# A change to a kernel

A Trainium2 kernel in raw Bass. Each change is traced through the code before it is run; then its result is given, and at the end why.

## The inputs

From the reference program:

~~~python
D_MODEL = 1024
BATCH = 1
SEQ = 512
DEPTH = 1
CHUNK = 64
EPS = 1e-6
NEG = -1e30
SWA_HEADS = 8
SWA_KV_HEADS = 2
SWA_HEAD_DIM = 64
SWA_WINDOW = 128
SWA_WINDOW_CHUNKS = SWA_WINDOW // CHUNK
MLA_HEADS = 8
MLA_Q_RANK = 256
MLA_KV_RANK = 128
MLA_NOPE_DIM = 64
MLA_ROPE_DIM = 32
MLA_V_DIM = 64
MLA_Q_BLOCK = 128
ROPE_THETA = 10000.0
SWA_Q_COLS = SWA_HEADS * SWA_HEAD_DIM
SWA_KV_COLS = SWA_KV_HEADS * SWA_HEAD_DIM
IN_COLS = SWA_Q_COLS + 2 * SWA_KV_COLS + MLA_Q_RANK + MLA_KV_RANK + MLA_ROPE_DIM
D_MIX = SWA_HEADS * SWA_HEAD_DIM + MLA_HEADS * MLA_V_DIM
PEER_HEADS = 8
PEER_N_KEYS = 128
PEER_N_EXPERTS = PEER_N_KEYS * PEER_N_KEYS
PEER_KEY_DIM = 128
PEER_TOPK = 16
PEER_TOKEN_BLOCK = 128
kernel_name = "hybrid_swa_mla_peer_adaln_block"
_drawn_inputs = setup_inputs
def setup_inputs(seed: int = 0) -> dict:
    key = jax.random.key(seed)
    ks = jax.random.split(key, 24)
    f32 = jnp.float32
    L = DEPTH
    def nrm(k, shape, scale):
        return jax.random.normal(k, shape, f32) * scale
    def gain(k, shape):
        return 1.0 + 0.05 * jax.random.normal(k, shape, f32)
    x = jax.random.normal(ks[0], (BATCH, SEQ, D_MODEL), f32)
    c = jax.random.normal(ks[1], (BATCH, D_MODEL), f32)
    positions = (jnp.arange(SEQ, dtype=jnp.int32)[None, :]
                 + jax.random.randint(ks[2], (BATCH, 1), 0, 1024, dtype=jnp.int32))
    return {
        'x': x,
        'c': c,
        'positions': positions,
        'w_ada': nrm(ks[3], (L, D_MODEL, 6 * D_MODEL), 0.5 * D_MODEL ** -0.5),
        'b_ada': nrm(ks[4], (L, 6 * D_MODEL), 0.02),
        'norm1_g': gain(ks[5], (L, D_MODEL)),
        'norm2_g': gain(ks[6], (L, D_MODEL)),
        'w_in': nrm(ks[7], (L, D_MODEL, IN_COLS), D_MODEL ** -0.5),
        'swa_q_norm': gain(ks[8], (L, SWA_HEAD_DIM)),
        'swa_k_norm': gain(ks[9], (L, SWA_HEAD_DIM)),
        'swa_sinks': nrm(ks[10], (L, SWA_HEADS), 1.0),
        'mla_q_a_norm': gain(ks[11], (L, MLA_Q_RANK)),
        'mla_kv_a_norm': gain(ks[12], (L, MLA_KV_RANK)),
        'mla_w_uq': nrm(ks[13], (L, MLA_Q_RANK, MLA_HEADS * (MLA_NOPE_DIM + MLA_ROPE_DIM)), MLA_Q_RANK ** -0.5),
        'mla_w_ukv': nrm(ks[14], (L, MLA_KV_RANK, MLA_HEADS * (MLA_NOPE_DIM + MLA_V_DIM)), MLA_KV_RANK ** -0.5),
        'mla_q_norm': gain(ks[15], (L, MLA_NOPE_DIM + MLA_ROPE_DIM)),
        'mla_k_norm': gain(ks[16], (L, MLA_NOPE_DIM + MLA_ROPE_DIM)),
        'w_out': nrm(ks[17], (L, D_MIX, D_MODEL), D_MIX ** -0.5),
        'peer_w_query': nrm(ks[18], (L, D_MODEL, PEER_HEADS * PEER_KEY_DIM), D_MODEL ** -0.5),
        'peer_sub_keys': nrm(ks[19], (L, PEER_HEADS, 2, PEER_N_KEYS, PEER_KEY_DIM // 2), (PEER_KEY_DIM // 2) ** -0.5),
        'peer_u': nrm(ks[20], (L, PEER_N_EXPERTS, D_MODEL), D_MODEL ** -0.5),
        'peer_v': nrm(ks[21], (L, PEER_N_EXPERTS, D_MODEL), PEER_HEADS ** -0.5),
    }
def setup_inputs(seed=0):
    import zlib
    import numpy as np
    out = dict(_drawn_inputs(seed))
    spreads = {}
    factors = {'norm1_g': 4.591,
     'swa_q_norm': 6.842,
     'swa_k_norm': 7.026,
     'mla_q_a_norm': 8.0,
     'mla_kv_a_norm': 4.289,
     'mla_q_norm': 8.0,
     'mla_k_norm': 8.0,
     'norm2_g': 5.47}
    for name, (base, spread) in spreads.items():
        noise = np.random.default_rng([zlib.crc32(name.encode()), seed]).standard_normal(out[name].shape)
        drawn = base * np.exp(spread * noise) if base else spread * noise
        out[name] = __import__('jax').numpy.asarray(drawn.astype(out[name].dtype))
    for name, factor in factors.items():
        out[name] = (out[name] * factor).astype(out[name].dtype)
    return out
~~~

## The kernel

This version passes the check below. Parts that the changes do not touch are left out, as marked.

~~~python
import concourse.bass as bass
from concourse import mybir
from concourse.alu_op_type import AluOpType as ALU
from contextlib import ExitStack
F32 = mybir.dt.float32
F32R = mybir.dt.float32r
I32 = mybir.dt.int32
U32 = mybir.dt.uint32
ACT = mybir.ActivationFunctionType
X = mybir.AxisListType.X
P = 128
D = 1024
T = 512
KD = D // P
TT = T // P
# ... lines 16 to 29 left out
PH, NK, KTOP, PD = 8, 128, 16, 64
NT = NK
# ... lines 32 to 45 stand in the diff
PW = 260
PI2_A, PI2_B, PI2_C = 6.28125, 0.0019350051879882812, 3.019916050e-07
# ... lines 48 to 50 left out
def build(nc, xT, c, positions, position_cols, w_ada, b_ada, norm1_g, norm2_g, w_in, swa_q_norm, swa_k_norm,
# ... lines 52 to 54 left out
    with ctx:
        def sem(name):
            return ctx.enter_context(nc.semaphore(name))
        BASE = 16512
        END = 229344
        def region(start, entries):
            out, at = [], start
            for name, shape, dt in entries:
                size = 4
                for s in shape[1:]:
                    size *= s
                out.append(nc.alloc_sbuf_tensor_at(name, shape, dt, offset=at))
                at += (size + 31) // 32 * 32
            assert at <= END, (name, at - END)
            return out, at
        (res, ident, ones, iota, cT, b_cols, ada, g1, g2, gs, eps, spent, rms2), at0 = region(BASE, [
            ("res", [P, KD, T], F32),
            ("ident", [P, P], F32), ("ones", [P, P], F32), ("iota", [P, P], F32),
            ("cT", [P, KD], F32), ("b_cols", [P, 6 * KD], F32), ("ada", [P, 6 * KD], F32),
            ("g1", [P, KD], F32), ("g2", [P, KD], F32), ("gs", [P, KD], F32), ("eps", [P, 1], F32), ("spent", [P, 3], F32), ("rms2", [P, TT], F32)])
        ring, at1 = region(at0, [(f"ring{i}", [P, KD, CH], F32) for i in range(3)])
        (hT,), at2 = region(at1, [("hT", [P, KD, T], F32)])
        (oT,), _ = region(at1, [("oT", [P, KD, T], F32)])
        (m_late,), _ = region(at0, [("m_late", [P, 2, 2 * MH, QK], F32)])
        (wlo0, whi0, wlo2), _ = region(at0, [("wlo0", [P, KD, CH], F32R), ("whi0", [P, KD, CH], F32R), ("wlo2", [P, KD, CH], F32R)])
        (oTlo,), _ = region(at1, [("oTlo", [P, KD, T], F32R)])
# ... lines 81 to 104 left out
        ang = kvm_flat[:, 1024:1024 + TT * 32].rearrange("p (t s f) -> p t s f", t=TT, s=2)
        turns = kvm_flat[:, 1280:1280 + TT * 32].rearrange("p (t s f) -> p t s f", t=TT, s=2)
# ... lines 107 to 113 stand in the diff
        (y_more,), _ = region(at2, [("y_more", [P, D], F32)])
        (h2T,), at_h = region(at3, [("h2T", [P, KD, T], F32)])
        (skT, rstd2), at_h = region(at_h, [("skT", [P, PH, NK], F32), ("rstd2", [P, T], F32)])
        (whi1,), _ = region(at_h, [("whi1", [P, KD, CH], F32R)])
        (oThi,), _ = region(at2, [("oThi", [P, KD, T], F32R)])
        (sout0, sout1), at_h = region(at_h, [("sout0", [P, 2 * PH, NK], F32), ("sout1", [P, 2 * PH, NK], F32)])
        (sout2,), _ = region(at0, [("sout2", [P, 2 * PH, NK], F32)])
        sout = (None, sout1, sout0, sout2)
        (accs_late,), at_a = region(at_h, [("accs_late", [P, 2, CH], F32)])
        (s, sv, six, ab, best, bi, bia, qr, IJW, eW, eS), at_t = region(at3, [
            ("s", [P, 2 * PH, NK], F32), ("sv", [P, 2, PH, KTOP], F32), ("six", [P, 2, PH, KTOP], U32),
# ... lines 125 to 131 stand in the diff
        assert at_q <= at_t
        (wS, E, Ef, E2, wg, aa, cc, spread), at_t = region(at_t, [
            ("wS", [P, P], F32), ("E", [P, SLOTS], U32), ("Ef", [P, SLOTS], F32), ("E2", [P, SU - SLOTS], U32),
# ... lines 135 to 137 left out
        raw, at4 = region(at4, [(f"raw{b}", [P, D], F32) for b in range(3)])
        hi, at4 = region(at4, [(f"hi{b}", [P, D], F32R) for b in range(3)])
        lo, at4 = region(at4, [(f"lo{b}", [P, D], F32R) for b in range(3)])
        act_out, at4 = region(at4, [(f"act_out{b}", [P, TD], F32) for b in range(2)])
        rows, at4 = region(at4, [(f"rows{b}", [P, D], F32) for b in range(3)])
        row_res, _ = region(BASE, [(f"row_res{b}", [P, D], F32) for b in range(4)])
        x_part = rows[0]
# ... lines 145 to 156 stand in the diff
        sixf = ps[:, 1, 0:2 * SLOTS].rearrange("p (a h k) -> p a h k", a=2, h=PH)
# ... lines 158 to 164 stand in the diff
        keys = nc.dram_tensor("keys", (TT, P, 2 * PH * NK), F32).ap()
# ... lines 166 to 244 left out
        w_ready = sem("w_ready")
        oh_used = sem("oh_used")
        g_sb = sem("g_sb")
        g_out = sem("g_out")
# ... lines 249 to 254 left out
        x_cols = sem("x_cols")
        x_tok_ready = sem("x_tok_ready")
        e_ready = sem("e_ready")
# ... lines 258 to 263 stand in the diff
        row_in = [sem(f"row_in{b}") for b in range(NROWS)]
        row_used = sem("row_used")
        aa_gelu = sem("aa_gelu")
        cc_ready = sem("cc_ready")
# ... lines 268 to 273 stand in the diff
        a_out = [sem(f"a_out{b}") for b in range(2)]
        gate_in = [sem(f"gate_in{b}") for b in range(2)]
        act_back = [sem(f"act_back{b}") for b in range(4)]
        c_mul = sem("c_mul")
        c_hi = sem("c_hi")
        c_lo = sem("c_lo")
# ... lines 280 to 339 left out
            return slice(half * HT, (half + 1) * HT)
# ... lines 341 to 373 stand in the diff
            return of[:, :, ND * P:T]
        def gathered_more(of):
            return of[:, :, TD:ND * P].unsqueeze(3).to_broadcast([P, KD, XT, XR])
        block = ctx.enter_context(nc.Block())
        @block.sync
        def _(sp):
            def load_chunk(n):
# ... lines 381 to 383 left out
                _, w, j, cols = chunks[n]
# ... lines 385 to 397 left out
            sp.wait_ge(mix_ps, NMIX)
# ... lines 399 to 405 stand in the diff
                sp.dma_start(raw[m % 3][:], src).then_inc(t_in[m % 3], 16)
# ... lines 407 to 415 left out
            for p in range(1, TT):
# ... lines 417 to 433 stand in the diff
                    if m == (6 if p == 1 else build_at[p - 1] + 3):
                        sp.wait_ge(s_free, p)
                        sp.wait_ge(s_out[p], 16)
                        sp.dma_start(s[:].rearrange("p a n -> p (a n)"), keys[p]).then_inc(s_in, 16)
# ... lines 438 to 453 stand in the diff
            for n in range(NT):
# ... lines 455 to 459 left out
            sp.wait_ge(row_used, 2 * SU - 5)
            sp.dma_start(res[:, KD // 2:KD, :], x1[:, KD // 2:KD, :]).then_inc(x1_in[0], 16)
            sp.wait_ge(row_used, 2 * SU)
# ... lines 463 to 468 left out
        def _(pool):
# ... lines 470 to 477 left out
            def sum_squares(out, squares, ready, done, count):
                for k in range(1, count):
                    pool.wait_ge(ready, k + 1)
                    if k > 1:
                        pool.wait_ge(done, k - 1)
                    nc.gpsimd.tensor_tensor(out, squares[:, 0, :] if k == 1 else out, squares[:, k, :], ALU.add).then_inc(done, 1)
# ... lines 484 to 493 left out
            def low_u(m):
                pool.wait_ge(t_hi, m + 1)
                nc.gpsimd.tensor_tensor(lo[m % 3][:], raw[m % 3][:], hi[m % 3][:].bitcast(F32), ALU.subtract).then_inc(u_lo, 1)
            def gather(g):
# ... lines 498 to 505 left out
                table, slot_ = (u_rows, g) if g < SU else (v_rows, g - SU)
                at = E[:, slot_:slot_ + 1] if slot_ < SLOTS else E2[:, slot_ - SLOTS:slot_ - SLOTS + 1]
                nc.gpsimd.indirect_dma_start(rows[g % NROWS], None, table,
# ... lines 509 to 515 stand in the diff
                    g += 1
            while g < 2 * SU:
# ... lines 518 to 520 left out
        def _(act):
            steps = [0]
            def settled(ins):
                steps[0] += 1
                ins.then_inc(act_step, 1)
                act.wait_ge(act_step, steps[0])
            act.sem_inc(gelu_done, 1)
            act.sem_inc(g_sb, 2)
# ... lines 529 to 549 left out
            nc.scalar.activation(rstd1, ps[:, 6, :], ACT.Sqrt, bias=eps[:], scale=1.0 / D).then_inc(sd1, 1)
            for j in direct:
                act.wait_ge(ada_row, direct.index(j) + 1)
                nc.scalar.activation(ada_rows(j)[:, 0:row_cols(j)], row_ps(j)[:, 0:row_cols(j)], ACT.Copy).then_inc(ada_row_sb, 1)
# ... lines 554 to 561 left out
            def copy_z(n, tt):
# ... lines 563 to 569 left out
                nc.scalar.activation(dst, src, ACT.Copy).then_inc(z_sb, 1)
# ... lines 571 to 591 left out
            for tt in range(TT):
                act.wait_ge(zt_ps, tt + 1)
                nc.scalar.activation(kcT[:, :, tt * P:(tt + 1) * P], ps[:, tt, :].rearrange("p (g t) -> p g t", g=4),
                                     ACT.Copy).then_inc(zt_sb, 1)
            def copy_projections(tt):
# ... lines 597 to 599 left out
                nc.scalar.activation(mq[:, 512:768], ps[:, 1, 0:256], ACT.Copy).then_inc(up_sb, 1)
                act.wait_ge(up_ps, 2 * tt + 2)
                nc.scalar.activation(kvm[:, tt, :], ps[:, 2:4, :].rearrange("p a b -> p (a b)"), ACT.Copy).then_inc(up_sb, 1)
# ... lines 603 to 615 left out
            def copy_queries(tt):
                act.wait_ge(zq_ps, tt + 1)
                nc.scalar.activation(qTs[:, :, tt * P:(tt + 1) * P], ps[:, tt, :].rearrange("p (g t) -> p g t", g=SG),
                                     ACT.Copy).then_inc(zq_sb, 1)
# ... lines 620 to 660 left out
            def exponentials(u):
                kind, b, _, _ = units[u]
# ... lines 663 to 674 left out
            def copy_pt(u):
                kind, b, _, _ = units[u]
# ... lines 677 to 680 left out
                nc.scalar.activation(pt[:, u % 3, slots_, :], ps[:, 4 + u % 2, :].rearrange("p (s q) -> p s q", q=P)[:, slots_, :],
                                     ACT.Copy).then_inc(pt_sb, 1)
# ... lines 683 to 689 left out
            for u in range(NU):
# ... lines 691 to 702 left out
                if 24 <= u < 24 + KD // 2:
                    nc.scalar.activation(oThi[:, u - 24, :], oT[:, u - 24, :], ACT.Copy).then_inc(o_hi, 1)
            def high_w(key):
                n = place[key]
                act.wait_ge(chunk_in[slot[n][0]], 16 * (slot[n][1] + 1))
                nc.scalar.activation(parts[key][0][:], chunk(n), ACT.Copy).then_inc(w_hi, 1)
            act.wait_ge(o_sb, NU)
            for k in range(KD // 2, KD):
                nc.scalar.activation(oThi[:, k, :], oT[:, k, :], ACT.Copy).then_inc(o_hi, 1)
# ... lines 712 to 723 left out
            def root_half(half):
                act.wait_ge(ms2, half + 1)
                cols = slice(2 * half, 2 * half + 2)
                nc.scalar.activation(rms2[:, cols], ps[:, 5, cols], ACT.Sqrt, bias=eps[:], scale=1.0 / D).then_inc(sd2, 1)
# ... lines 728 to 743 left out
            def high(m):
# ... lines 745 to 749 left out
                nc.scalar.activation(hi[m % 3][:], raw[m % 3][:], ACT.Copy).then_inc(t_hi, 1)
            for h in range(PH):
                act.wait_ge(qp_ps, h + 1)
                nc.scalar.activation(qpT[:, h, :], ps[:, h % 4, :], ACT.Copy).then_inc(qp_sb, 1)
# ... lines 754 to 769 left out
            def gelu(n):
                act.wait_ge(a_ps, n + 1)
                act.wait_ge(a_out[n % 2], 16 * (n // 2 + 1))
# ... lines 773 to 791 stand in the diff
                nc.scalar.activation(eW[:], eW[:], ACT.Exp).then_inc(best_exp, 1)
            def high_c(n):
# ... lines 794 to 820 stand in the diff
                    if n == search_at[p] + (9 if p == 0 else 14):
                        weights(p)
            high_c(2)
# ... lines 824 to 829 stand in the diff
        def _(pe):
# ... lines 831 to 833 left out
            def modulation(j):
                order = prepared.index(j)
                pe.wait_ge(acc_done, order + 1)
                for q in range(CH // P):
                    col = j * (CH // P) + q
# ... lines 839 to 859 left out
            pe.sem_inc(oh_used, 2)
# ... lines 861 to 971 left out
            def transposes(u):
                kind, b, _, _ = units[u]
# ... lines 974 to 982 left out
            def values(u):
                kind, b, sub, j0 = units[u]
                pe.wait_ge(pt_sb, u + 1)
                if u >= 2:
                    pe.wait_ge(o_sb, u - 1)
                tiles = key_tiles(kind, b)
                for slot, j, _, kb in pt_slots(kind, b):
                    half = j
                    v = z[:, kb, Z_V + half * SD:Z_V + (half + 1) * SD]
                    last = nc.tensor.matmul(ps[64 * half:64 * half + 64, out_bank(u), 0:P], v, pt[:, u % 3, slot, :],
                                            start=(kb == tiles[0]), stop=(kb == tiles[-1]))
                last.then_inc(o_ps, 1)
# ... lines 995 to 1029 left out
            def product4(key, hi_of, lo_of, hi_ready, lo_ready, w_count, done):
# ... lines 1031 to 1039 left out
                for j in range(4):
                    for k in range(KD):
                        last = nc.tensor.matmul(ps[:, j, :], wlo[:, k, j * P:(j + 1) * P], hi_of(k), start=False, stop=(k == KD - 1))
                    last.then_inc(done, 1)
# ... lines 1044 to 1115 left out
            for h in range(4, PH):
# ... lines 1117 to 1119 left out
                product(ps[:, h % 4, :], ("query", 1), (h % 4) * P, lambda k: h2hi[:, k, :], lambda k: h2lo[:, k, :]).then_inc(qp_ps, 1)
                if h in (4, 6):
                    modulation({4: 10, 6: 11}[h])
            pe.wait_ge(qp_ps, PH)
# ... lines 1124 to 1143 left out
            def turn_tokens(part, done):
                pe.wait_ge(x_cols, done)
                if done == 1:
                    pe.wait_ge(s_copied, TT)
                else:
                    pe.wait_ge(row_used, SLOTS)
                for k in range(KD):
                    cols = slice(k * P, (k + 1) * P)
# ... lines 1152 to 1158 stand in the diff
                    cols = slice(k * P, (k + 1) * P)
                    nc.tensor.matmul(out, hi[n % 3][:, cols], dense(h2hi, k), start=(k == 0), stop=False)
# ... lines 1161 to 1168 stand in the diff
                for t in range(HB):
                    last = nc.tensor.matmul(ps[:, 2 + half, t * P:(t + 1) * P], ohJ[half][:, t, :], ohW[half][:, t, :],
                                            start=True, stop=True)
                last.then_inc(oh_used, 1)
            def turn_slots(p):
                pe.wait_ge(ijw_ready, p)
                for f in range(3):
                    last = nc.tensor.transpose(ps[:, 6, f * P:(f + 1) * P], IJW[:, f, :, :], ident[:])
# ... lines 1177 to 1193 stand in the diff
                pe.wait_ge(v_lo, n + 1)
                pe.wait_ge(c_lo, n + 1)
                if n == 0:
                    pe.wait_ge(g_sb, NGROUPS + 2)
                for d in (1, 2, 3, 6, 7, 4, 5, 0) if n == 0 else range(KD):
                    if n == 0 and d == 7:
                        pe.wait_ge(gelu_done, NT + 1)
                    if n == 0 and d == 4:
                        pe.wait_ge(row_used, SU)
# ... lines 1203 to 1213 left out
            pe.wait_ge(c_lo, NT)
            for d in D_LAST:
# ... lines 1216 to 1222 left out
                if d == D_LAST[0]:
                    pe.wait_ge(row_used, 2 * SU)
                    pe.wait_ge(spread_ready, 1)
                nc.tensor.transpose(ps[:, d, ND * P:T], y_tok[:, cols], ident[:])
                nc.tensor.matmul(ps[:, d, TD:ND * P], y_more[:, cols], spread[:], start=True, stop=True).then_inc(y_ps, 1)
        @block.vector
        def _(dve):
            steps = [0]
            def settled(ins):
                steps[0] += 1
                ins.then_inc(dve_step, 1)
                dve.wait_ge(dve_step, steps[0])
            tt_ = nc.vector.tensor_tensor
# ... lines 1236 to 1328 left out
            nc.vector.tensor_scalar(rz[:, :, SH:10], ss[:, :, SH:10], 1.0 / SD, EPS, ALU.mult, ALU.add).then_inc(z_var, 1)
# ... lines 1330 to 1340 left out
            def sum_queries(tt):
                dve.wait_ge(zq_stat, tt + 1)
                nc.vector.tensor_reduce(ss[:, tt, 0:SH], zsq_q.rearrange("p (h d) -> p h d", d=SD), X, ALU.add).then_inc(zq_summed, 1)
# ... lines 1344 to 1395 left out
            def bias_and_max(u):
# ... lines 1397 to 1409 left out
                else:
                    settled(nc.vector.memset(ps[0:64, u % 3, b * P + 64:(b + 1) * P], NEG))
                    nc.vector.tensor_reduce(nm[:, u % 4, 0:1], ps[:, u % 3, 0:nk], X, ALU.max, negate=True).then_inc(biased, 1)
            def scale_probs(u):
                kind, b, _, _ = units[u]
# ... lines 1415 to 1443 left out
            def low_w(key, count):
                dve.wait_ge(w_hi, count)
                whi, wlo = parts[key]
                tt_(wlo[:], chunk(place[key]), whi[:].bitcast(F32), ALU.subtract).then_inc(w_split, 1)
# ... lines 1448 to 1451 left out
            for k in range(KD):
                dve.wait_ge(o_hi, k + 1)
                tt_(oTlo[:, k, :], oT[:, k, :], oThi[:, k, :].bitcast(F32), ALU.subtract).then_inc(o_split, 1)
# ... lines 1455 to 1457 left out
            for m in range(KD - 2):
                dve.wait_ge(mix_ps, m + 1)
                nc.vector.scalar_tensor_tensor(out=res[:, m, :], in0=ps[:, m % 4, :], scalar=ada[:, 2 * KD + m:2 * KD + m + 1],
                                               in1=res[:, m, :], op0=ALU.mult, op1=ALU.add).then_inc(x1_ready, 1)
                if m == 4:
                    modulate(7)
            def add_mix(i):
                m, half, bank = LAST_MIX[i]
                dve.wait_ge(mix_ps, KD - 2 + i + 1)
                nc.vector.scalar_tensor_tensor(out=res[:, m, half_of(half)], in0=ps[:, bank, half_of(half)],
                                               scalar=ada[:, 2 * KD + m:2 * KD + m + 1],
                                               in1=res[:, m, half_of(half)], op0=ALU.mult, op1=ALU.add).then_inc(x1_ready, 1)
            def low_w_half(key, count, half):
                dve.wait_ge(w_hi, count)
# ... lines 1472 to 1484 left out
            def low_h2(half, k):
                dve.wait_ge(h2_hi, half * KD + k + 1)
                nc.vector.scalar_tensor_tensor(out=h2lo[:, k, half_of(half)], in0=h2T[:, k, half_of(half)],
                                               scalar=ada[:, 3 * KD + k:3 * KD + k + 1],
                                               in1=h2hi[:, k, half_of(half)].bitcast(F32), op0=ALU.add, op1=ALU.subtract).then_inc(h2_split, 1)
# ... lines 1490 to 1534 left out
            def row_dot(g):
                if g == SLOTS:
                    dve.wait_ge(x_tok_ready, 2)
                dve.wait_ge(row_in[g % NROWS], 16 * (g // NROWS + 1))
                row = rows[g % NROWS]
                nc.vector.scalar_tensor_tensor(out=row, in0=row, scalar=1.0, in1=x_tok, op0=ALU.mult, op1=ALU.mult,
                                               accum_out=aa[:, g:g + 1]).then_inc(row_used, 1)
            def search(p, pause):
# ... lines 1543 to 1553 left out
                if p == 0:
                    dve.wait_ge(key_ps, TT)
# ... lines 1556 to 1563 stand in the diff
                settled(nc.vector.tensor_copy(first_ps, sv[:, 0, :, :]))
                tt_(cand[:, :, 0:half * KTOP].rearrange("p h (i j) -> p h i j", j=KTOP),
                    first_ps[:, :, 0:half].unsqueeze(3).to_broadcast([P, PH, half, KTOP]),
# ... lines 1567 to 1569 left out
                tt_(eW[:], best[:], best[:, :, 0:1].to_broadcast([P, PH, KTOP]), ALU.subtract).then_inc(best_ready, 1)
# ... lines 1571 to 1575 left out
                settled(nc.vector.scalar_tensor_tensor(out=past_ps, in0=qr[:, 0, :, :], scalar=float(half),
                                                       in1=qr_ps, op0=ALU.is_ge, op1=ALU.mult))
                tt_(ab[:, 0, :, :], qr[:, 0, :, :], past_ps, ALU.add)
# ... lines 1579 to 1591 stand in the diff
                settled(nc.vector.reciprocal(eR, eS[:]))
# ... lines 1593 to 1600 stand in the diff
                    .then_inc(eq_ready, 1)
                tt_(ohJ[half][:], each, ps[:, 6, P + col:P + col + HB].unsqueeze(2).to_broadcast([P, HB, P]), ALU.is_equal)\
                    .then_inc(oh_ready, 1)
            tt_(x_part[:].rearrange("p (k c) -> p k c", k=KD), gathered(h2hi).bitcast(F32), gathered(h2lo).bitcast(F32), ALU.add)\
                .then_inc(x_cols, 1)
            settled(search(0, lambda: None))
            def expert_numbers():
                return nc.vector.scalar_tensor_tensor(out=Ef[:].rearrange("p (h k) -> p h k", h=PH), in0=IJW[:, 0, :, :], scalar=float(NK),
                                                      in1=IJW[:, 1, :, :], op0=ALU.mult, op1=ALU.add)
            settled(expert_numbers())
            nc.vector.tensor_copy(E[:], Ef[:]).then_inc(e_ready, 1)
# ... lines 1612 to 1620 stand in the diff
                pauses = 0
                def pause():
                    nonlocal pauses
                    fill((pauses + 1) * FILL[p] // PAUSES - pauses * FILL[p] // PAUSES)
# ... lines 1625 to 1656 stand in the diff
                tt_(lo[m % 3][:], raw[m % 3][:], hi[m % 3][:].bitcast(F32), ALU.subtract).then_inc(v_lo, 1)
            def row_sum(n):
# ... lines 1659 to 1666 left out
                else:
# ... lines 1668 to 1678 stand in the diff
            weigh(0)
# ... lines 1680 to 1696 left out
            for i, d in enumerate(D_LAST):
# ... lines 1698 to 1700 left out
                nc.vector.scalar_tensor_tensor(out=res[:, d, :], in0=ps[:, d, :], scalar=ada[:, 5 * KD + d:5 * KD + d + 1],
                                               in1=res[:, d, :], op0=ALU.mult, op1=ALU.add).then_inc(y_sb, 1)
def kernel(**inputs):
# ... lines 1704 to 1709 left out
    sent = {
# ... lines 1711 to 1728 left out
    sent = {n: np.ascontiguousarray(v) for n, v in sent.items()}
# ... lines 1730 to 1736 left out
~~~

## The check

Each version is built for the chip and then run in the instruction-level simulator with its race detector on. The run must end, and the outputs must be finite and agree with the reference within bounds. A version can fail by a data race, a semaphore race, a deadlock, NaN or inf, wrong values, a read of memory that it has not written, or a refusal by the build. The simulator fills memory that was never written with NaN and refuses most reads of bytes that still belong to an earlier tile.

## Change 1, to the kernel above

~~~diff
--- before.py
+++ after.py
@@ -32,14 +32,14 @@
 HB = 4
 CH = 512
 DOT_BANKS = (7, 0)
-TORD = (3, 0, 1, 2)
+TORD = (3, 2, 0, 1)
 ND = TT - 1
 XT = 32
 XR = P // XT
 TD = ND * P - XT
 SLOTS = PH * KTOP
 SU = SLOTS + SLOTS // XR
-S0, SEARCH, BUILD, GP, GB = 9, 15, P // (2 * HB), 16, 4
+S0, SEARCH, GP, GB = 11, 17, 16, 4
 NROWS = 7
 NC = KTOP // 2 * (KTOP + 1)
 MASKED = 1e33
@@ -107,7 +107,9 @@
         spare = [qkT[:].rearrange("p a t -> p (a t)")[:, 4096:8192].rearrange("p (k n) -> p k n", k=KD),
                  qkc[:].rearrange("p a g t -> p (a g t)").rearrange("p (k n) -> p k n", k=KD)]
         rstd1 = pb[:].rearrange("p a j k -> p (a j k)")[:, 0:T]
+        (stage_few,), _ = region(at0, [("stage_few", [P, NT, P - XT], F32)])
         (stage,), at_c = region(at0, [("stage", [P, NT, P], F32)])
+        stages = {p: stage_few if TORD[p] == ND - 1 else stage for p in range(1, TT)}
         assert at_c == at2
         (qpT,), _ = region(at1, [("qpT", [P, PH, T], F32)])
         (h2hi, h2lo), at3 = region(at2, [("h2hi", [P, KD, T], F32R), ("h2lo", [P, KD, T], F32R)])
@@ -125,7 +127,7 @@
             ("ab", [P, 2, PH, KTOP], F32), ("best", [P, PH, KTOP], F32), ("bi", [P, PH, KTOP], U32),
             ("bia", [P, 2, PH, KTOP], U32), ("qr", [P, 2, PH, KTOP], F32), ("IJW", [P, 3, PH, KTOP], F32),
             ("eW", [P, PH, KTOP], F32), ("eS", [P, PH], F32)])
-        (eq,), at_q = region(at_t, [("eq", [P, KTOP, 2, PH, KTOP], F32)])
+        (eq,), at_q = region(at_t, [("eq", [P, 2, PH, KTOP, KTOP], F32)])
         (cand, eqI), at_t = region(at_t, [("cand", [P, PH, NC], F32), ("eqI", [P, 2, HB, P], F32)])
         ohJ, at_t = region(at_t, [(f"ohJ{b}", [P, HB, P], F32) for b in range(2)])
         ohW, at_t = region(at_t, [(f"ohW{b}", [P, HB, P], F32) for b in range(2)])
@@ -145,12 +147,13 @@
         rows = [t[:] for t in rows + row_res]
         (late,), at_l = region(END - KD * CH * 4, [("late", [P, KD, CH], F32)])
         spare.append(late[:])
-        gate, at5 = region(at3, [(f"gate{b}", [P, ND - 1, GB, P], F32) for b in range(2)])
-        act_in, at5 = region(at5, [(f"act_in{b}", [P, TD], F32) for b in range(4)])
-        cf, at5 = region(at5, [(f"cf{b}", [P, TD], F32) for b in range(2)])
+        gate, at5 = region(at3, [(f"gate{b}", [P, ND, GB, P], F32) for b in range(2)])
+        act_in, at5 = region(at5, [(f"act_in{b}", [P, ND * P], F32) for b in range(4)])
+        cf, at5 = region(at5, [(f"cf{b}", [P, ND * P], F32) for b in range(2)])
         chi, at5 = region(at5, [(f"chi{b}", [P, TD], F32R) for b in range(4)])
         clo, at5 = region(at5, [(f"clo{b}", [P, TD], F32R) for b in range(4)])
-        (y_tok,), at5 = region(at5, [("y_tok", [P, D], F32)])
+        (y_tok,), at_y = region(at_t, [("y_tok", [P, D], F32)])
+        assert at_y <= at_a
         assert at5 <= at_t - 2 * SLOTS * 4 - 4 * (3 * SU + 2 * XT)
         ps = ctx.enter_context(nc.psum_tensor("ps", [P, 8, 512], F32))
         ada_ps = ps[:, 7, 0:6 * KD]
@@ -158,7 +161,7 @@
         first_ps = ps[:, 2, 0:SLOTS].rearrange("p (h k) -> p h k", h=PH)
         qr_ps, past_ps = (ps[:, 2, a * SLOTS:(a + 1) * SLOTS].rearrange("p (h k) -> p h k", h=PH) for a in (1, 2))
         eR = ps[:, 2, 3 * SLOTS:3 * SLOTS + PH]
-        gates = nc.dram_tensor("gates", (ND - 1, P, NT, P), F32).ap()
+        gates = {p: nc.dram_tensor(f"gates{p}", (P, NT, stages[p].shape[2]), F32).ap() for p in range(1, TT - 1)}
         gelus = nc.dram_tensor("gelus", (NT, P, TD), F32).ap()
         x1 = nc.dram_tensor("x1", (P, KD, T), F32).ap()
         more = nc.dram_tensor("more", (2, XT, SLOTS), F32).ap()
@@ -258,6 +261,7 @@
         x1_out = sem("x1_out")
         x1_in = [sem(f"x1_in{b}") for b in range(2)]
         more_ready = sem("more_ready")
+        resident = sem("resident")
         more_out = sem("more_out")
         more_in = sem("more_in")
         spread_ready = sem("spread_ready")
@@ -268,6 +272,7 @@
         t_in = [sem(f"t_in{b}") for b in range(3)]
         t_hi = sem("t_hi")
         u_lo = sem("u_lo")
+        own_lo = sem("own_lo")
         v_lo = sem("v_lo")
         a_ps = sem("a_ps")
         gelu_done = sem("gelu_done")
@@ -341,33 +346,55 @@
         z_order = (1, 2, 0)
         def z_bank(q):
             return q % 6 if q < 2 * TT else 6
-        build_at = {p: S0 + (p - 1) * (SEARCH + BUILD) + SEARCH for p in range(1, TT)}
-        search_at = {p: build_at[p] - SEARCH for p in range(1, TT)}
-        search_at[0] = 0
-        steps_of = {p: BUILD if p < TT - 1 else BUILD - XT // (2 * HB) for p in range(1, TT)}
-        tail_at = build_at[TT - 1] + steps_of[TT - 1]
-        building = {build_at[p] + i: (p, i) for p in range(1, TT) for i in range(steps_of[p])}
-        FILL, PAUSES, LAST = {1: 9, 2: 10, 3: 10}, 15, NT - 4
-        MORE_TILES = NT - 4 - (tail_at + 2)
-        def products(i):
-            return 3 if i % 4 == 3 else 2
+        groups_of = {p: (P - XT if TORD[p] == ND - 1 else P) // HB for p in range(1, TT)}
+        GROUPS_A_TILE = {p: 2 if p < TT - 1 else 1 for p in range(1, TT)}
+        first_group = {p: sum(groups_of[e] for e in range(1, p)) for p in range(1, TT + 1)}
+        search_at, build_at = {0: 0}, {}
+        for p in range(1, TT):
+            search_at[p] = S0 if p == 1 else build_at[p - 1] + groups_of[p - 1] // GROUPS_A_TILE[p - 1]
+            build_at[p] = search_at[p] + SEARCH
+        building = {}
+        for p in range(1, TT):
+            for quad in range(groups_of[p]):
+                building.setdefault(build_at[p] + quad // GROUPS_A_TILE[p], (p, []))[1].append(quad)
+        tail_at = build_at[TT - 1] + groups_of[TT - 1] // GROUPS_A_TILE[TT - 1]
+        assert tail_at < NT - 4
+        FILL, PAUSES, LAST = {1: 10, 2: 12, 3: 12}, 15, NT - 4
+        turn_at = build_at[TT - 1] + 15
+        rows_at, done = {}, FILL[1]
+        for n in sorted(building):
+            p = building[n][0]
+            if n == build_at[p] and p > 1:
+                done += FILL[p]
+            if p < TT - 1:
+                rows_at[n] = 3 if (n - build_at[p]) % 4 == 3 else 2
+            elif n == turn_at - 1:
+                rows_at[n] = SLOTS - done
+            else:
+                rows_at[n] = 0 if n == turn_at else min(2, SU - done)
+            done += rows_at[n]
+            assert n != turn_at or done == SLOTS
+        assert done == SU
         row_step = []
         for p in range(1, TT):
-            row_step += [search_at[p] + 2 + j * (SEARCH - 2) // FILL[p] for j in range(FILL[p])]
-            row_step += [build_at[p] + i for i in range(steps_of[p]) for _ in range(products(i))]
-        assert len(row_step) >= SLOTS
+            row_step += [search_at[p] + 2 + j * PAUSES // FILL[p] for j in range(FILL[p])]
+            row_step += [n for n in sorted(building) if building[n][0] == p for _ in range(rows_at[n])]
         sums_at = [j * LAST // SU for j in range(SU)]
-        more_at = tail_at + 2 + MORE_TILES
-        row_step = row_step[:SLOTS] + [tail_at + 2 + j * MORE_TILES // (SU - SLOTS) for j in range(SU - SLOTS)] + \
-            [NT + n for n in sums_at]
+        more_at = tail_at + 3
+        row_step += [NT + n for n in sums_at]
         assert len(row_step) == 2 * SU
+        own_low = list(range(build_at[TT - 1] + 3, tail_at, 3))
+        def low_done(m):
+            mine = sum(o <= m for o in own_low)
+            return (own_lo, mine) if m in own_low else (u_lo, m + 1 - mine)
         D_LAST = tuple(range(KD // 2, KD)) + tuple(range(KD // 2))
         assert [(2 * SU - j) % NROWS for j in (7, 6)] == [5, 6]
         x_tok = ps[:, 4:6, :].rearrange("p a c -> p (a c)")
         v_rows = v_tiles.rearrange("n p d -> (n p) d")
-        def group(p, i, half):
-            return (p - 1) * 2 * BUILD + 2 * i + half
-        NGROUPS = 2 * sum(steps_of.values())
+        def group(p, c):
+            return first_group[p] + c
+        NGROUPS = first_group[TT]
+        assert all(g % 2 == 0 for g in first_group.values())
         def dense(of, k):
             return of[:, k, 0:TD]
         def gathered(of):
@@ -399,7 +426,7 @@
             sp.dma_start(skT[:], sub_keys).then_inc(sk_in, 16)
             def load_tile(m):
                 if 3 <= m < NT + 3:
-                    sp.wait_ge(u_lo, m - 2)
+                    sp.wait_ge(*low_done(m - 3))
                 elif m >= NT + 3:
                     sp.wait_ge(v_lo, m - NT - 2)
                 src = u_tiles[m] if m < NT else v_tiles[m - NT]
@@ -417,17 +444,18 @@
                 sp.wait_ge(s_copied, p + 1)
                 sp.dma_start(keys[p], sout[p][:].rearrange("p a n -> p (a n)")).then_inc(s_out[p], 16)
             def send_gates(p, part):
-                sp.wait_ge(g_sb, p * 2 * BUILD + 2)
+                sp.wait_ge(g_sb, first_group[p + 1] + 2)
                 part_ = slice(part * (NT // GP), (part + 1) * (NT // GP))
-                sp.dma_start(gates[p - 1, :, part_, :], stage[:, part_, :]).then_inc(g_out, 16)
+                sp.dma_start(gates[p][:, part_, :], stages[p][:, part_, :]).then_inc(g_out, 16)
             def load_weights(n):
                 if n >= 4:
                     sp.wait_ge(c_mul, n - 3)
                 if n % GB == 0:
                     b = n // GB
-                    sp.dma_start(gate[b % 2][:], gates[:, :, n:n + GB, :].rearrange("a p i t -> p a i t")).then_inc(gate_in[b % 2], 16)
+                    for p in range(1, TT - 1):
+                        sp.dma_start(gate[b % 2][:, TORD[p], :, 0:stages[p].shape[2]], gates[p][:, n:n + GB, :]).then_inc(gate_in[b % 2], 16)
                 sp.wait_ge(a_out[n % 2], 16 * (n // 2 + 2))
-                sp.dma_start(act_in[n % 4][:], gelus[n]).then_inc(act_back[n % 4], 16)
+                sp.dma_start(act_in[n % 4][:, 0:TD], gelus[n]).then_inc(act_back[n % 4], 16)
             for m in range(6, NT + 2):
                 load_tile(m)
                 for p in range(1, TT):
@@ -438,16 +466,16 @@
                 for p in range(2, TT):
                     if 0 <= m - 4 - search_at[p] < GP:
                         send_gates(p - 1, m - 4 - search_at[p])
-                if m == build_at[TT - 1] + 6:
+                if m == build_at[1] + 6:
                     sp.wait_ge(more_ready, 1)
                     sp.dma_start(more[0], Ef[P - XT:P, :]).then_inc(more_out, 16)
                     sp.dma_start(more[1], IJW[P - XT:P, 2, :, :].rearrange("p h k -> p (h k)")).then_inc(more_out, 16)
-                if m == build_at[TT - 1] + 8:
+                if m == build_at[1] + 8:
                     sp.wait_ge(more_out, 32)
                     sp.dma_start(E2[:].bitcast(F32), more[0].rearrange("t (r k) -> (t r) k", r=XR)).then_inc(more_in, 16)
                     sp.dma_start(wg[:, SLOTS:SU], more[1].rearrange("t (r k) -> (t r) k", r=XR)).then_inc(more_in, 16)
-                if m == tail_at + 4:
-                    sp.wait_ge(oh_used, NGROUPS + 2)
+                if m == tail_at:
+                    sp.wait_ge(w_ready, TT - 1)
                     sp.wait_ge(g_out, 16 * GP * (ND - 1))
                     for n in range(4):
                         load_weights(n)
@@ -509,7 +537,8 @@
                                              bass.IndirectOffsetOnAxis(ap=at, axis=0)).then_inc(row_in[g % NROWS], 16)
             g = 0
             for m in range(NT):
-                low_u(m)
+                if m not in own_low:
+                    low_u(m)
                 most = g + (1 if m < build_at[1] else 3)
                 while g < min(2 * SU, most) and (row_step[g - NROWS] <= m - 2 if g >= NROWS else m >= S0 + 3 + g):
                     gather(g)
@@ -773,19 +802,21 @@
                 nc.scalar.activation(act_out[n % 2][:], ps[:, DOT_BANKS[n % 2], 0:TD], ACT.Gelu).then_inc(gelu_done, 1)
                 act.wait_ge(gelu_done, n + 3)
                 act.dma_start(gelus[n], act_out[n % 2][:]).then_inc(a_out[n % 2], 16)
-            def weigh_one_hot(p, i, half):
-                q = group(p, i, half)
-                if q == group(p, 0, 0):
+            def weigh_one_hot(p, c):
+                q = group(p, c)
+                half = q % 2
+                if c == 0:
                     act.wait_ge(w_ready, p)
                 act.wait_ge(eq_ready, q + 1)
                 for t in range(HB):
-                    col = (2 * i + half) * HB + t
+                    col = c * HB + t
                     last = nc.scalar.activation(ohW[half][:, t, :], eqI[:, half, t, :], ACT.Copy, scale=wS[:, col:col + 1])
                 last.then_inc(ohw_ready, 1)
-            def copy_gates(p, i, half):
-                q, col = group(p, i, half), (2 * i + half) * HB
+            def copy_gates(p, c):
+                q, col = group(p, c), c * HB
+                half = q % 2
                 act.wait_ge(oh_used, q + 3)
-                nc.scalar.activation(stage[:, :, col:col + HB],
+                nc.scalar.activation(stages[p][:, :, col:col + HB],
                                      ps[:, 2 + half, :].rearrange("p (t i) -> p i t", t=HB), ACT.Copy).then_inc(g_sb, 1)
             def weights(p):
                 act.wait_ge(best_ready, p + 1)
@@ -794,27 +825,34 @@
                 act.wait_ge(c_mul, n + 1)
                 if n >= 4:
                     act.wait_ge(y_ps, n - 3)
-                nc.scalar.activation(chi[n % 4][:], cf[n % 2][:], ACT.Copy).then_inc(c_hi, 1)
+                nc.scalar.activation(chi[n % 4][:], cf[n % 2][:, 0:TD], ACT.Copy).then_inc(c_hi, 1)
+            def copy_resident(b):
+                if b >= 2:
+                    act.wait_ge(c_mul, GB * (b - 1))
+                nc.scalar.activation(gate[b % 2][:, TORD[TT - 1], :, :], stage[:, b * GB:(b + 1) * GB, :], ACT.Copy).then_inc(resident, 1)
             for n in range(NT):
                 if n >= 1:
                     high(n + 2)
                 if n in building:
-                    p, i = building[n]
-                    for half in range(2):
-                        weigh_one_hot(p, i, half)
+                    p, cs = building[n]
+                    for c in cs:
+                        weigh_one_hot(p, c)
                     gelu(n)
-                    if i == 0 and p == 1:
+                    if n == build_at[p] and p == 1:
                         act.wait_ge(s_out[1], 16)
                         act.wait_ge(s_out[3], 16)
-                    if i == 0 and p >= 2:
+                    if n == build_at[p] and p >= 2:
                         act.wait_ge(g_out, 16 * GP * (p - 1))
-                    for half in range(2):
-                        copy_gates(p, i, half)
+                    for c in cs:
+                        copy_gates(p, c)
                     continue
                 if n == more_at:
                     act.wait_ge(row_used, SU)
                     nc.scalar.activation(ps[:, 1, 0:SU], aa[:], ACT.Gelu).then_inc(aa_gelu, 1)
                 gelu(n)
+                if n == tail_at:
+                    copy_resident(0)
+                    copy_resident(1)
                 if n >= NT - 2:
                     high_c(n - (NT - 2))
                 for p in range(TT):
@@ -824,6 +862,8 @@
             for n in range(NT):
                 if n + 2 < NT:
                     high(NT + n + 2)
+                if n % GB == GB - 1 and n + 5 < NT:
+                    copy_resident((n + 5) // GB)
                 if n + 3 < NT:
                     high_c(n + 3)
         @block.tensor
@@ -1152,7 +1192,7 @@
                     last = nc.tensor.transpose(x_tok[:, cols], part[:, cols], ident[:])
                 last.then_inc(x_tok_ready, 1)
             def dot(n):
-                pe.wait_ge(u_lo, n + 1)
+                pe.wait_ge(*low_done(n))
                 pe.wait_ge(gelu_done, n + 1)
                 out = ps[:, DOT_BANKS[n % 2], 0:TD]
                 for k in range(KD):
@@ -1161,8 +1201,9 @@
                     nc.tensor.matmul(out, hi[n % 3][:, cols], dense(h2lo, k), start=False, stop=False)
                     last = nc.tensor.matmul(out, lo[n % 3][:, cols], dense(h2hi, k), start=False, stop=(k == KD - 1))
                 last.then_inc(a_ps, 1)
-            def token_gates(p, i, half):
-                q = group(p, i, half)
+            def token_gates(p, c):
+                q = group(p, c)
+                half = q % 2
                 pe.wait_ge(oh_ready, q + 1)
                 pe.wait_ge(ohw_ready, q + 1)
                 pe.wait_ge(g_sb, q + 1)
@@ -1177,17 +1218,17 @@
                 last.then_inc(ijw_ps, 1)
             for n in range(NT):
                 if n in building:
-                    p, i = building[n]
-                    if i == 0:
+                    p, cs = building[n]
+                    if n == build_at[p]:
                         turn_slots(p)
+                    if n == turn_at:
+                        turn_tokens(y_tok, 2)
                     dot(n)
-                    for half in range(2):
-                        token_gates(p, i, half)
+                    for c in cs:
+                        token_gates(p, c)
                 else:
                     if n == 4:
                         turn_tokens(x_part, 1)
-                    if n == tail_at + 1:
-                        turn_tokens(y_tok, 2)
                     dot(n)
             def mix(n):
                 m = NT + n
@@ -1556,8 +1597,8 @@
                     for sent in range(1, TT):
                         dve.wait_ge(s_out[sent], 16)
                 if p >= 2:
-                    dve.wait_ge(oh_used, group(p - 1, steps_of[p - 1], 0) + 2)
-                    dve.wait_ge(g_sb, group(p - 1, steps_of[p - 1], 0) + 2)
+                    dve.wait_ge(oh_used, first_group[p] + 2)
+                    dve.wait_ge(g_sb, first_group[p] + 2)
                 nc.vector.tensor_copy(sixf, six[:])
                 half = KTOP // 2
                 second = sv[:, 1, :, :]
@@ -1579,13 +1620,15 @@
                 settled(tt_(ab[:, 1, :, :], qr[:, 1, :, :], past_ps, ALU.subtract))
                 for j in range(KTOP):
                     last = nc.vector.scalar_tensor_tensor(
-                        out=eq[:, j, :, :, :], in0=ab[:], scalar=float(j),
+                        out=eq[:, :, :, :, j], in0=ab[:], scalar=float(j),
                         in1=sixf[:, :, :, j].unsqueeze(3).to_broadcast([P, 2, PH, KTOP]),
                         op0=ALU.is_equal, op1=ALU.mult)
                     if j % 6 == 5:
                         pause()
                 settled(last)
-                settled(nc.vector.tensor_reduce(IJW[:, 0:2, :, :], eq[:].rearrange("p j a h k -> p a h k j"), X, ALU.add))
+                if p == 2:
+                    dve.wait_ge(more_out, 32)
+                settled(nc.vector.tensor_reduce(IJW[:, 0:2, :, :], eq[:], X, ALU.add))
                 pause()
                 dve.wait_ge(best_exp, p + 1)
                 settled(nc.vector.tensor_reduce(eS[:], eW[:], X, ALU.add))
@@ -1593,8 +1636,9 @@
                 pause()
                 out = wg[:, 0:SLOTS].rearrange("p (h k) -> p h k", h=PH) if p == 0 else IJW[:, 2, :, :]
                 return tt_(out, eW[:], eR.unsqueeze(2).to_broadcast([P, PH, KTOP]), ALU.mult)
-            def one_hot(p, i, half):
-                q, col = group(p, i, half), (2 * i + half) * HB
+            def one_hot(p, c):
+                q, col = group(p, c), c * HB
+                half = q % 2
                 dve.wait_ge(oh_used, q + 1)
                 each = iota[:].unsqueeze(1).to_broadcast([P, HB, P])
                 tt_(eqI[:, half, :, :], each, ps[:, 6, col:col + HB].unsqueeze(2).to_broadcast([P, HB, P]), ALU.is_equal)\
@@ -1612,9 +1656,12 @@
             settled(nc.vector.memset(aa[:], 0.0))
             nc.vector.tensor_reduce(spread[:], ident[:].rearrange("p (t r) -> p t r", r=XR), X, ALU.add).then_inc(spread_ready, 1)
             g = 0
+            def low_u(m):
+                dve.wait_ge(t_hi, m + 1)
+                tt_(lo[m % 3][:], raw[m % 3][:], hi[m % 3][:].bitcast(F32), ALU.subtract).then_inc(own_lo, 1)
             def fill(count):
                 nonlocal g
-                for _ in range(min(count, SLOTS - g)):
+                for _ in range(count):
                     row_dot(g)
                     g += 1
             for p in range(1, TT):
@@ -1625,32 +1672,38 @@
                     pauses += 1
                 search(p, pause).then_inc(ijw_ready, 1)
                 assert pauses == PAUSES
-                if p == TT - 1:
-                    settled(expert_numbers())
-                    nc.vector.tensor_copy(Ef[:].bitcast(U32), Ef[:]).then_inc(more_ready, 1)
                 dve.wait_ge(ijw_ps, p)
                 nc.vector.tensor_copy(wS[:], ps[:, 6, 2 * P:3 * P]).then_inc(w_ready, 1)
-                for i in range(steps_of[p]):
-                    for half in range(2):
-                        one_hot(p, i, half)
-                    fill(products(i))
-            assert g == SLOTS
+                for n in sorted(building):
+                    if building[n][0] != p:
+                        continue
+                    for c in building[n][1]:
+                        one_hot(p, c)
+                    if n == build_at[1]:
+                        settled(expert_numbers())
+                        nc.vector.tensor_copy(Ef[:].bitcast(U32), Ef[:]).then_inc(more_ready, 1)
+                    if n + 1 in own_low:
+                        low_u(n + 1)
+                    if n == turn_at - 3:
+                        tt_(y_tok[:].rearrange("p (k t r) -> p k t r", k=KD, r=XR), gathered_more(h2hi).bitcast(F32),
+                            gathered_more(h2lo).bitcast(F32), ALU.add).then_inc(x_cols, 1)
+                    fill(rows_at[n])
+            assert g == SU
             def weigh(n):
                 b, r = n // GB, n % GB
-                dve.wait_ge(gate_in[b % 2], 16 * (b // 2 + 1))
+                dve.wait_ge(gate_in[b % 2], 16 * (TT - 2) * (b // 2 + 1))
                 dve.wait_ge(act_back[n % 4], 16 * (n // 4 + 1))
                 if n == 0:
                     dve.wait_ge(g_sb, NGROUPS + 2)
+                if r == 0:
+                    dve.wait_ge(resident, b + 1)
                 if n >= 2:
                     dve.wait_ge(c_lo, n - 1)
-                c, a = cf[n % 2], act_in[n % 4]
-                sent = (ND - 1) * P
-                tt_(c[:, 0:sent].rearrange("p (a t) -> p a t", t=P), a[:, 0:sent].rearrange("p (a t) -> p a t", t=P),
-                    gate[b % 2][:, :, r, :], ALU.mult)
-                tt_(c[:, sent:TD], a[:, sent:TD], stage[:, n, 0:TD - sent], ALU.mult).then_inc(c_mul, 1)
+                tt_(cf[n % 2][:].rearrange("p (a t) -> p a t", t=P), act_in[n % 4][:].rearrange("p (a t) -> p a t", t=P),
+                    gate[b % 2][:, :, r, :], ALU.mult).then_inc(c_mul, 1)
             def low_c(n):
                 dve.wait_ge(c_hi, n + 1)
-                tt_(clo[n % 4][:], cf[n % 2][:], chi[n % 4][:].bitcast(F32), ALU.subtract).then_inc(c_lo, 1)
+                tt_(clo[n % 4][:], cf[n % 2][:, 0:TD], chi[n % 4][:].bitcast(F32), ALU.subtract).then_inc(c_lo, 1)
             def low_v(n):
                 m = NT + n
                 dve.wait_ge(t_hi, m + 1)
@@ -1668,11 +1721,11 @@
                     dve.wait_ge(row_used, g)
                     nc.vector.scalar_tensor_tensor(out=y[:], in0=row, scalar=cc[:, n:n + 1], in1=y[:],
                                                    op0=ALU.mult, op1=ALU.add).then_inc(row_used, 1)
-            dve.wait_ge(oh_used, NGROUPS + 2)
-            tt_(y_tok[:].rearrange("p (k t r) -> p k t r", k=KD, r=XR), gathered_more(h2hi).bitcast(F32), gathered_more(h2lo).bitcast(F32), ALU.add)\
-                .then_inc(x_cols, 1)
-            for g in range(SLOTS, SU):
-                row_dot(g)
+            for b in range(4):
+                nc.vector.memset(act_in[b][:, TD:ND * P], 0.0)
+            for b in range(2):
+                last = nc.vector.memset(gate[b][:, ND - 1, :, P - XT:P], 0.0)
+            settled(last)
             dve.wait_ge(aa_gelu, 1)
             dve.wait_ge(more_in, 32)
             tt_(cc[:], ps[:, 1, 0:SU], wg[:], ALU.mult).then_inc(cc_ready, 1)
~~~

### Trace

1. Hunks in order.
 - Constants: TORD becomes (3,2,0,1), S0 11, SEARCH 17.
 - SBUF: `stage_few` aliases `stage`; `eq` is relaid; `gate`, `act_in`, `cf` grow; `y_tok` moves to `at_t`. `gates` becomes one DRAM tensor per p.
 - Semaphores `resident` and `own_lo` are new, and the schedule tables are rewritten.
 - SP: tile loads, gate sends and loads, the `more` transfers, the guard before `load_weights`.
 - Pool: skips some `low_u`. ACT: one-hots by c, `copy_resident`, `high_c` on `0:TD`. PE: `low_done`, earlier `turn_tokens(y_tok, 2)`.
 - DVE: `eq` layout, a `more_out` wait, `low_u`, earlier extra rows, memsets, a single multiply in `weigh`.

2. Schedule. `groups_of` is 24, 32, 32. Then search_at[1]=11, build_at[1]=28, search_at[2]=40, build_at[2]=57, search_at[3]=73, build_at[3]=90, tail_at=122 (<124), turn_at=105. first_group is 0, 24, 56, 88, all even, so `q % 2` equals `c % 2`.
 Rows: 10, then 27 over steps 28..39 gives 37; +12+36 gives 85; +12 gives 97; 28 over 90..103 gives 125; step 104 takes 3 to reach 128; 105 takes 0; sixteen steps of 2 reach 160 = SU. Both assertions hold, and `row_step` has 160+160 entries.

3. Space, relative to at3. `gate` 12288, `act_in` to 18432, `cf` to 21504, `chi` to 27136, `clo` to 32768. The search tiles end at 16416, cand/eqI/ohJ/ohW at 33056, the small tiles at 36768. The assertion's limit is 36768-1024-2176 = 33568, so 32768 fits. `y_tok` ends at 40864, under at_a = 38912+4096 = 43008. Where at4 begins is left out. `y_tok` lies over `sout1` and `accs_late`; its DVE write at step 102 follows `dve.wait_ge(s_out[sent], 16)` and `key_ps` in search 0, and the late modulations precede those.

4. Split low parts. `own_low` is 93, 96, ..., 120. For m=92 `low_done` is (u_lo, 93); m=93 gives (own_lo, 1); m=94 gives (u_lo, 94); m=127 gives (u_lo, 118), and Pool makes exactly 118 increments. DVE writes `lo[m % 3]` after `t_hi` m+1, the same gate Pool uses; the waits inside `high` are left out. Can DVE block on it? At step 92 DVE needs `high(93)`, which ACT issues at n=91 before that step's one-hots, needing DVE only through step 90. No cycle.

5. Gathers against rows. Gather g is issued once `row_step[g-7] <= m-2`. Row 127 (step 104) needs row 120 (step 101), so m=103. Search 1: gather 9 is issued at m=23, while ACT at n=25, blocked in `weights(1)`, has already issued `high(27)`. Pool therefore reaches it. In search 3 row 96 needs `row_step[89]`=80, so m=82, below n=87 where ACT waits. These progress.

6. Extra tokens. TORD[1]=2, so the last 32 tokens of tile 2 are now found in p=1. `expert_numbers` runs at step 28, then `more_ready`; SP sends Ef and IJW at m=34 and reads back at m=36 after `more_out` 32. Could search 2 overwrite IJW under the DMA? `if p == 2: dve.wait_ge(more_out, 32)` stands before the reduce into IJW[:, 0:2], and IJW[:, 2] is written later still.

7. Second turn. PE at 105 waits `x_cols` 2 (step 102) and `row_used` 128 (step 104) before writing banks 4-5. DVE's row 128 at step 106 waits `x_tok_ready` 2. At step 104 DVE also needs only `high(105)` from ACT n=103. Neither the bank conflict nor a cycle arises.

8. Gate staging. p=1 fills 96 columns of `stage_few`; p=2 starts at n=57 after g_out 256, with sends at m=44..59, and `load_tile(59)` needs only low part 56, hence `high` from n=54. p=3 waits 512, with sends at m=77..92; tile 92 needs low part 89. Both are reachable. In DRAM, gates[1] and gates[2] are read after all 512.

9. The weakened guard: SP at m=122 waits `w_ready` 3 instead of `oh_used`. DMAs then write gate and act_in up to 18432, while eqI begins at 20768, so live one-hots are untouched. s, IJW, eW and cand were last used in search 3 or by `turn_slots(3)`, and `ijw_ps` precedes `w_ready`. `cf` does reach eqI, but `weigh(0)` waits `g_sb` 90.

10. Does `copy_resident(0)` read `stage` before ACT's own last `copy_gates` lands? It has no g_sb wait. Between them `gelu(122)` ends in `act.wait_ge(gelu_done, n + 3)`, waiting for a later activation on ACT; the Trainium skill on PSUM calls the ScalarE queue strict FIFO. With two initial credits (one printed, the other implied by bank reuse), 125 means gelu 122 completed, after q=87. The suspicion closes.

11. Steady tail. gate_in gets two increments of 16 per block, and DVE waits 32 per use. Block 2's loads wait `c_mul` 5, after block 0 has been consumed. `copy_resident(2)` at n=3 waits `c_mul` 4; DVE's `weigh(8)` waits `resident` 3 and needs `c_lo` 7, from `high_c(6)` issued right after that copy. Last, n=119 copies block 31. No block is overwritten early.

12. Unwritten columns. DMA fills gate[:, 2, :, 0:96], gate[:, 0] fully, ACT fills gate[:, 1]; DVE memsets gate[:, 2, :, 96:128] and act_in columns 352..383, disjoint from the DMAs, then `settled(last)`. The products there are zero and `high_c`/`low_c` read only 0:TD. Tile order 0, 1, 2 matches p=2, 3, 1.

13. `eq[:, :, :, :, j]` is a strided three-dimension write; the reduce over the innermost j sums the same sixteen terms, and the bytes are still 16384.

14. No fault follows from the printed lines. The riskiest new access is ACT's read of `stage` in `copy_resident`, closed by the `gelu_done` wait, followed by the SP loads under `w_ready` 3, closed by the offsets in step 9. The remaining doubt is in left-out waits (`high`, `gather`). The forecast is a pass.

Verdict before the run: it passes the check (chance of passing: 77 in 100).

### Result

The version passed the check. It also gave the right result on a Trainium2 chip.

## Why change 1 passed

A near version failed with a data race:

~~~text
RaceCondition: Single-core race (core 0)
READ(act_in0_161) without proper synchronization with prior op WRITE(act_in0_161) which is DVE instruction #1552, but this READ is only synchronized with DVE instructions through #1551.
Prior Instruction I-17262 : DVE Memset out=[dt.float32@act_in0_161_set+352:[[384, 128], [1, 32]]] mode=Const constant=0 
Current Instruction I-17275 : DVE TensorTensor wait:S[resident]>=1 out=[dt.float32@cf0_165_set:[[384, 128], [1, 384]]] in=[dt.float32@act_in0_161_set:[[384, 128], [1, 384]], dt.float32@gate0_159_set:[[1536, 128], [512, 3], [1, 128]]] op=AluOpType.mult  update:S[c_mul]++1
~~~

From that version to this one:

~~~diff
--- before.py
+++ after.py
@@ -863,5 +863,5 @@
                 if n + 2 < NT:
                     high(NT + n + 2)
-                if n >= 4 and n % GB == 3 and n + 5 < NT:
+                if n % GB == GB - 1 and n + 5 < NT:
                     copy_resident((n + 5) // GB)
                 if n + 3 < NT:
@@ -1725,5 +1725,6 @@
                 nc.vector.memset(act_in[b][:, TD:ND * P], 0.0)
             for b in range(2):
-                nc.vector.memset(gate[b][:, ND - 1, :, P - XT:P], 0.0)
+                last = nc.vector.memset(gate[b][:, ND - 1, :, P - XT:P], 0.0)
+            settled(last)
             dve.wait_ge(aa_gelu, 1)
             dve.wait_ge(more_in, 32)
~~~

The place that the near version's message points to is the zeroing of the padding columns. Change 1 widens `act_in` from TD = 352 to ND * P = 384 columns. The `gelus` DMA fills only `0:TD`, so DVE itself memsets columns 352 to 383, and likewise the last 32 columns of `gate[b][:, ND - 1]`. `weigh(0)` then reads all 384 columns on DVE. Its waits on `gate_in`, `act_back`, `g_sb` and `resident` name other producers; none covers the memsets.

The line that covers them is `settled(last)`: it increments `dve_step` from the last memset and makes DVE wait for that value. In the near version no memset carried that increment and no such wait stood there. Its message names the pair: Memset I-17262 on `act_in0` at offset 352, 32 wide, and TensorTensor I-17275 reading 384 columns, synchronized only through DVE #1551 while the memset is #1552. The other hunk mends a second fault, which this message does not report: with `n >= 4` ACT never issued `copy_resident(2)` at n = 3, so by the printed lines `resident` would stop at 2 while `weigh(8)` waits for 3.

The rule is from the message, and the Trainium skill on VectorE agrees: without a semaphore, a same-engine read-after-write is not made safe by the pipeline drain. That page also measures that one intervening DVE op removes the stale read, and several stand between here; whether the near version would go wrong on a chip is not run.

The trace in hindsight. The forecast was right. Step 12 decided it: it found the columns that no DMA fills, gave them to the DVE memsets and quoted `settled(last)`. It did not say that this wait orders DVE against itself, and step 14 called the `stage` read the riskiest access instead. Step 3 rested on the left-out start of `at4` and the left-out late modulations, step 4 on the waits inside `high`, step 5 on those in `gather`, and step 10 on a second `gelu_done` credit that is not printed. The pass and the correct chip run leave none of these as a failure in the cases run.

To carry over. When a change pads a buffer with a memset and the same VectorE later reads the padding, check for an explicit drain or a semaphore wait on the memset itself or on a later compute op of the same in-order queue, since waits on the DMA or ScalarE writers of the other columns do not by themselves cover it.
